# A change to a kernel

A Trainium2 kernel in raw Bass. Each change is traced through the code before it is run; then its result is given, and at the end why.

## The inputs

From the reference program:

~~~python
D_MODEL = 1024
BATCH = 1
SEQ = 256
DEPTH = 1
SB_HEADS = 8
SB_HEAD_DIM = 64
SB_WIDTH = SB_HEADS * SB_HEAD_DIM
SB_BLOCK = 128
POOL_WINDOWS = (2, 4, 8, 16)
POOL_GROUPS = 4
POOL_GROUP_DIM = 64
POOL_WIDTH = POOL_GROUPS * POOL_GROUP_DIM
GM_GROUPS = 4
GM_GROUP_DIM = 64
GM_WIDTH = GM_GROUPS * GM_GROUP_DIM
GM_CHUNK = 128
N_BRANCH = 3
D_FF = 4 * D_MODEL
RMS_EPS = 1e-6
IN_SIZES = (SB_WIDTH, SB_WIDTH, SB_WIDTH, POOL_WIDTH, GM_WIDTH, GM_WIDTH, N_BRANCH * D_MODEL)
D_IN = sum(IN_SIZES)
IN_SPLITS = tuple(int(s) for s in np.cumsum(IN_SIZES)[:-1])
DEPTH_2 = 2
N_MIXERS = 2
N_CONV_LAYERS = (DEPTH_2 + 1) // 2
N_ATTN_LAYERS = DEPTH_2 // 2
N_HEADS = 16
HEAD_DIM = D_MODEL // N_HEADS
MOBA_BLOCK = 256
MOBA_TOP_K = 3
Q_CHUNK = 64
CONV_WIDTH = 31
D_FF_2 = 4 * D_MODEL
N_MOD = 6
EPS = 1e-6
_drawn_inputs = setup_inputs
def setup_inputs(seed=0):
    out = dict(first_inputs(seed))
    for name, value in second_inputs(seed + 1).items():
        if name != "x":
            out[name + "_2"] = value
    return out
def setup_inputs(seed=0):
    import zlib
    import numpy as np
    out = dict(_drawn_inputs(seed))
    spreads = {}
    factors = {'gm_gain': 4.664,
     'b_spatial': 3.01,
     'mix_norm_g_2': 3.805,
     'conv_b_in_2': 8.0,
     'conv_dw_b_2': 8.0,
     'conv_ln_g_2': 4.692,
     'conv_ln_b_2': 8.0,
     'conv_b_out_2': 8.0,
     'attn_q_norm_g_2': 8.0,
     'attn_k_norm_g_2': 8.0}
    for name, (base, spread) in spreads.items():
        noise = np.random.default_rng([zlib.crc32(name.encode()), seed]).standard_normal(out[name].shape)
        drawn = base * np.exp(spread * noise) if base else spread * noise
        out[name] = __import__('jax').numpy.asarray(drawn.astype(out[name].dtype))
    for name, factor in factors.items():
        out[name] = (out[name] * factor).astype(out[name].dtype)
    return out
~~~

## The kernel

This version passes the check below. Parts that the changes do not touch are left out, as marked.

~~~python
from contextlib import ExitStack
import numpy as np
import concourse.bass as bass
from concourse import mybir
ALU = mybir.AluOpType
ACT = mybir.ActivationFunctionType
AX = mybir.AxisListType
F32 = mybir.dt.float32
F32R = mybir.dt.float32r
I32 = mybir.dt.int32
P = 128
SEQ = 256
TT = SEQ // P
D = 1024
KT = D // P
# ... lines 16 to 21 left out
HD = 64
# ... lines 23 to 32 left out
U_OUT = 25
U_MLP = (29, 73, 121)
U_CIN, U_COUT = 61, 69
U_QKV, U_WO = 105, 117
N_UNITS = 153
C_ID, C_ONE, C_TRI, C_M01, C_KEEP, C_NEG, C_DIST, C_END = 0, 128, 256, 384, 512, 640, 768, 1152
PARAMS = {}
# ... lines 40 to 66 left out
def build_kernel(nc, x, w_in, w_pool, pool_scale, gm_gain, w_spatial, b_spatial, w_br_sb, w_br_pool,
# ... lines 68 to 73 left out
    with ctx:
# ... lines 75 to 91 left out
        X = place("X", [P, TT, D])
# ... lines 93 to 97 left out
        modT = place("modT", [P, 96])
        cond = place("cond", [P, 16])
        stat = place("stat", [P, 352])
# ... lines 101 to 105 left out
        big = area("big", 33792)
# ... lines 107 to 109 left out
        ada_raw = ada_area("ada_raw", 0, [P, 2, 4, 512])
        ada_acc = acc_area("ada_acc", 0, [P, 512])
        row_a = row_area("row_a", 0, [P, D])
# ... lines 113 to 120 stand in the diff
        prow = big("prow", 16384, [P, 4, P])
        wsrow = big("wsrow", 18432, [P, 4, P])
        gate = big("gate", 0, [P, 6, TT, 512])
# ... lines 124 to 151 left out
        ps = ctx.enter_context(nc.psum_tensor("ps", [P, 8, 512], F32))
        ident = cst[:, C_ID:C_ID + P]
# ... lines 154 to 159 left out
        def par(name, j=0, n=1):
            at = PARAMS[name][0] + j
            return pcol[:, at:at + n]
        def sem(name):
            return ctx.enter_context(nc.semaphore(name))
# ... lines 165 to 167 left out
        used = sem("used")
# ... lines 169 to 171 left out
        ada_kept = sem("ada_kept")
# ... lines 173 to 183 left out
        pool_chain = sem("pool_chain")
        par_tr = sem("par_tr")
        par_ok = sem("par_ok")
# ... lines 187 to 192 stand in the diff
        tr_done = sem("tr_done")
        hT_hi = sem("hT_hi")
        hT_lo = sem("hT_lo")
        relu_done = sem("relu_done")
# ... lines 197 to 199 left out
        row_bc = sem("row_bc")
        row_kept = sem("row_kept")
# ... lines 202 to 223 left out
        merged = sem("merged")
# ... lines 225 to 248 left out
        ss_post = sem("ss_post")
# ... lines 250 to 260 left out
        def act_step(act, u, i=None, j=None):
            act.wait_ge(used, u + 1)
            if not isinstance(u, int) or u + RING < N_UNITS:
                split_hi(act, u + RING, slot_of(u, j))
        def dve_step(dve, u, j=None):
            if not isinstance(u, int) or u + RING < N_UNITS:
                split_lo(dve, u + RING, slot_of(u, j))
        def slot_of(u, j):
            return (u if j is None else j) % RING
        def load(sp, n, src, j=None):
# ... lines 271 to 274 left out
            sp.dma_start(dst, src).then_inc(raw_landed[slot], 16)
        def rows3(w):
            return w.rearrange("(k p) n -> p k n", p=P)
        def unit_w(pe, u, j, act_h, act_l, k0, bank, first, nk=4):
# ... lines 279 to 282 left out
            for ct in range(UNIT // nk // P):
                o = ps[:, bank + ct // 2, (ct % 2) * SEQ:(ct % 2 + 1) * SEQ]
                c = slice(ct * P, (ct + 1) * P)
                for k in range(nk):
                    mm(pe, o, wh[:, k, c], act_h[:, k0 + k], first and k == 0 and ct % 2 == 0)
                    mm(pe, o, wh[:, k, c], act_l[:, k0 + k])
                    last = mm(pe, o, wl[:, k, c], act_h[:, k0 + k])
# ... lines 290 to 296 stand in the diff
            wl = lo[:, slot].rearrange("p (k n) -> p k n", k=nk)
            parts = UNIT // nk // cols
            for tt in range(TT):
                t = slice(tt * P, (tt + 1) * P)
                for c in range(parts):
                    o = outs(tt, c)
                    n = slice(c * cols, (c + 1) * cols)
                    for k in range(nk):
# ... lines 305 to 328 stand in the diff
                if mod is not None and k % 2:
                    if k > 1:
                        act.wait_ge(hT_lo, 8 * b + k - 1)
                    nc.scalar.activation(lo_tmp[:, 1], tr_bank(k), ACT.Identity, bias=bias(k),
                                         scale=scale(k)).then_inc(hT_full, 1)
                nc.scalar.activation(hTh[:, k], tr_bank(k), ACT.Identity, bias=bias(k),
                                     scale=scale(k)).then_inc(hT_hi, 1)
        def hT_dve(dve, fill, b, scale, bias, mod=None):
            for k in range(KT):
                if k % 2 == 0:
                    dve.wait_ge(hT_hi, 8 * b + k + 2)
                if scale is None:
                    nc.vector.tensor_tensor(hTl[:, k], tr_bank(k), hTh[:, k].bitcast(F32),
                                            ALU.subtract).then_inc(hT_lo, 1)
                elif bias is None:
                    nc.vector.scalar_tensor_tensor(out=hTl[:, k], in0=tr_bank(k), scalar=scale(k),
                                                   in1=hTh[:, k].bitcast(F32), op0=ALU.mult,
                                                   op1=ALU.subtract).then_inc(hT_lo, 1)
                else:
                    if k % 2:
                        dve.wait_ge(hT_full, 4 * mod + k // 2 + 1)
                    else:
                        link(dve, nc.vector.tensor_scalar(lo_tmp[:, 0], tr_bank(k), scale(k), bias(k),
                                                          ALU.mult, ALU.add))
                    nc.vector.tensor_tensor(hTl[:, k], lo_tmp[:, k % 2], hTh[:, k].bitcast(F32),
                                            ALU.subtract).then_inc(hT_lo, 1)
        links = {"dve": 0, "act": 0, "pool": 0}
        def link(dve, ins):
            links["dve"] += 1
            ins.then_inc(dve_chain, 1)
            dve.wait_ge(dve_chain, links["dve"])
        def link_act(act, ins):
            links["act"] += 1
            ins.then_inc(act_chain, 1)
            act.wait_ge(act_chain, links["act"])
        def link_pool(pool, ins):
# ... lines 365 to 371 stand in the diff
            link(dve, nc.vector.tensor_scalar(y.bitcast(I32), y.bitcast(I32), -1.0, RSQRT_MAGIC,
                                              ALU.mult, ALU.add))
            link(dve, nc.vector.tensor_scalar(v, v, -0.5, None, ALU.mult))
            for _ in range(3):
                link(dve, nc.vector.tensor_tensor(a, y, y, ALU.mult))
                link(dve, nc.vector.tensor_tensor(a, a, v, ALU.mult))
# ... lines 378 to 445 stand in the diff
                                 skip_group_check=True)
            def first(c, u, j, chunk):
# ... lines 448 to 458 stand in the diff
                second(0, n + 2, s + 2, 2 * i + (8 * m + 1))
                if m < 2:
# ... lines 461 to 463 left out
                if m < 2:
                    ada_sum(pe, ada_loop(m, i)[1][0])
# ... lines 466 to 472 stand in the diff
                nc.scalar.activation(relu[:], ps[:, 4:6].rearrange("p b n -> p (b n)"),
                                     ACT.Relu).then_inc(relu_done, 1)
            def hi_of(par_, chunk):
                act.wait_ge(sq_done, chunk + 1)
# ... lines 477 to 482 stand in the diff
            hi_of(0, 8 * m)
            def body(u, s, js, chunk):
                for j in js:
                    if j % 4 == 1 and j < len(js) - 1:
                        act.wait_ge(used, u + (j + 1))
                        relu_of(chunk + j // 4)
                    act_step(act, u + j, j=s + j)
                    if j % 4 == 1 and j < len(js) - 1:
# ... lines 491 to 497 stand in the diff
                if free:
                    pool.wait_ge(hid_lo, chunk)
                nc.gpsimd.tensor_tensor(sqr[:], relu[:], relu[:], ALU.mult).then_inc(sq_done, 1)
# ... lines 501 to 505 left out
        ADA_MAP = [[(2, 0, 8), (3, 0, 9)], [(10, 0, 10), (11, 0, 11)], [(22, 1, 10), (23, 1, 11)]]
# ... lines 507 to 513 left out
        def ada_sum(pe, number):
            pe.wait_ge(ada_step, number * 8 + 16)
            pe.wait_ge(ada_kept, number + 1)
            for q in range(4):
                last = nc.tensor.matmul(ps[:, 6, q:q + 1], ada_acc[:, q * P:(q + 1) * P],
                                        ones[:, 0:1], start=True, stop=True)
            last.then_inc(ada_cols, 1)
        def ada_unit(dve, number, h):
            dve.wait_ge(ada_landed[h], number * 16 + 16)
            for k in range(4):
                step = number * 8 + (8 + 4 * h + k)
                w, s = ada_raw[:, h, k], cond[:, 4 * h + k:4 * h + k + 1]
                if h == 0 and k == 0:
                    ins = nc.vector.tensor_scalar(ada_acc[:], w, s, None, ALU.mult)
                else:
                    dve.wait_ge(ada_step, step)
                    ins = nc.vector.scalar_tensor_tensor(out=ada_acc[:], in0=w, scalar=s, in1=ada_acc[:],
                                                         op0=ALU.mult, op1=ALU.add)
# ... lines 532 to 542 stand in the diff
            at = bass.ds(c * 4 + 48 * layer, 4)
            nc.vector.tensor_tensor(modT[:, at], ps[:, 6, 0:4], ada_bT[:, at], ALU.add).then_inc(ada_kept, 1)
        def mlp_dve(dve, m):
            u0 = U_MLP[m]
            def lo_of(par_, chunk):
                dve.wait_ge(hid_hi, chunk + 1)
# ... lines 549 to 554 left out
            def body(u, s, js, chunk, ada):
                for j in js:
                    if ada is not None and j % 2 == 0:
                        ada_unit(dve, ada[j // 4][0], j // 2 % 2)
                    dve_step(dve, u + j, j=s + j)
                    if j % 4 == 1 and j < len(js) - 1:
                        lo_of(1 - j // 4, chunk + j // 4)
                    if ada is not None and j in (3, 7):
                        ada_keep(dve, ada[j // 7])
# ... lines 564 to 570 stand in the diff
            def first(n, j, c, h):
                load(sp, n, v1[:, 4 * h:4 * h + 4, bass.ds(c * 512, 512)], j)
            def second(n, j, c, h):
                load(sp, n, v2[:, bass.ds(c * 4, 4), h * 512:h * 512 + 512], j)
# ... lines 575 to 602 left out
        def mod_shift(layer, vec, k):
            return modT[:, (layer * 6 + vec) * 8 + k:(layer * 6 + vec) * 8 + k + 1]
        def mod_scale(layer, vec, k):
            return mod_shift(layer, vec + 1, k)
# ... lines 607 to 621 left out
        def pair(bank):
            return ps[:, bank:bank + 2]
        def row(v, n=D):
# ... lines 625 to 627 left out
        def _(sp):
# ... lines 629 to 667 left out
            for tt in range(TT):
                sp.wait_ge(x_ver, 2 * 5 + tt + 1)
                sp.dma_start(out[0, tt * P:(tt + 1) * P, :], X[:, tt]).then_inc(out_sem, 16)
            sp.wait_ge(out_sem, 32)
        @block.tensor
        def _(pe):
            pe.wait_ge(par_in, 16 * N_PAR_DMAS)
            pe.wait_ge(cst_in, 16)
            for g, (at, n) in enumerate(((0, N_MISC), (128, 96), (256, 124), (380, 124))):
                nc.tensor.transpose(ps[:, 0, at:at + n], prow[0:n, g], ident[0:n, 0:n])
# ... lines 678 to 684 stand in the diff
                unit_w(pe, 2 * c, None, hTh, hTl, 0, bank, True)
                if c == 0:
                    pe.wait_ge(hT_lo, 8)
# ... lines 688 to 727 left out
            for s in range(12):
# ... lines 729 to 745 left out
                if s == 9:
# ... lines 747 to 751 left out
                    last.then_inc(mix_done, 1)
                    pe.wait_ge(vn_ok, 1)
                    for g4 in range(4):
                        r = slice(HD * (g4 % 2), HD * (g4 % 2) + HD)
                        for tt in range(TT):
                            at = (g4 // 2) * SEQ + tt * P
                            last = mm(pe, ps[r, 6, at:at + P], gv[:, tt, g4 * HD:(g4 + 1) * HD],
                                      wsT[:, g4], True)
                    last.then_inc(mix_done, 1)
            pe.wait_ge(gate_kept, 6)
            pe.wait_ge(o_lo, 6)
            for c in range(2):
                unit_x(pe, U_BR + c, None, hidh, hidl, 0, lambda tt, _, c=c: ps[:, 2 * c + tt], True)
            pe.wait_ge(o_lo, 8)
# ... lines 766 to 801 stand in the diff
                last = mm(pe, ps[:, 4, 0:SEQ], ones, cacc[:, k], k == 0)
            last.then_inc(cs_sum, 1)
            pe.wait_ge(cs_sq, 1)
            for k in range(KT):
# ... lines 806 to 816 stand in the diff
                    pe.wait_ge(qk_kept, c - 1)
                for h in range(2):
                    unit_x(pe, U_QKV + 2 * c + h, None, hTh, hTl, 4 * h,
                           lambda tt, _: ps[:, chunk_bank(c) + tt], h == 0)
            def qk_transposes(src, first):
                pe.wait_ge(qk_n, 1 + first // 4)
                for f in range(4):
                    if first + f >= 2:
                        pe.wait_ge(qk_T, first + f - 1)
                    for k in (2 * f, 2 * f + 1):
                        for tt in range(TT):
                            at = (k % 2) * SEQ + tt * P
                            last = nc.tensor.transpose(ps[:, 6 + f % 2, at:at + P],
                                                       src[:, tt, k * P:(k + 1) * P], ident)
# ... lines 831 to 837 stand in the diff
            qk_transposes(Ks, 4)
            qkv(5)
            pe.wait_ge(row_kept, 3)
            for s in range(PAIRS + 3):
# ... lines 842 to 850 left out
                if 2 <= s < PAIRS + 2:
# ... lines 852 to 857 left out
                    for i in range(2):
                        for q in range(3):
                            c = slice(q * P, (q + 1) * P)
                            last = nc.tensor.transpose(ps[:, 2 + i, c], aS[:, k % 3, i, c], ident)
                    last.then_inc(s_tr, 1)
                if s >= 3:
                    k = s - 3
                    pe.wait_ge(s_pT, k + 1)
                    if k >= 2:
                        pe.wait_ge(hT_lo, 56 + k - 1)
                    for i in range(2):
                        r, v = slice(HD * i, HD * i + HD), slice((2 * k + i) * HD, (2 * k + i + 1) * HD)
                        mm(pe, ps[r, k % 2, 0:SEQ], Vs[:, 0, v], aT[:, k % 2, i, 0:SEQ], True)
# ... lines 871 to 878 stand in the diff
            for name, src in PAR_SRC:
                at, n = PARAMS[name]
# ... lines 881 to 884 left out
                else:
                    v = src.rearrange("a (k p) -> (a k) p", p=P)
                    act.dma_start(prow[at % P:at % P + n, at // P], v).then_inc(par_in, 16)
            act.dma_start(wsrow[:], w_spatial[0].rearrange("g t p -> t g p")).then_inc(par_in, 16)
            act.dma_start(inv[:], inv_count).then_inc(misc_in, 16)
            act.dma_start(gm_row[:], row(gm_gain[0])).then_inc(misc_in, 16)
# ... lines 891 to 942 left out
            for s in range(12):
# ... lines 944 to 955 left out
                if s % 2:
                    g = s // 2
                    nc.scalar.activation(gate[:, g], pair(chunk_bank(g)), ACT.Copy).then_inc(gate_kept, 1)
            act.wait_ge(o_val, 1)
            for k in range(2):
                nc.scalar.activation(hidh[:, 6 + k], gt[:, 0, k * SEQ:(k + 1) * SEQ], ACT.Copy).then_inc(o_hi, 1)
            act.wait_ge(mix_done, 1)
            for k in range(2):
                nc.scalar.activation(hidh[:, 4 + k], ps[:, 5, k * SEQ:(k + 1) * SEQ], ACT.Copy,
                                     scale=par("pool_scale", k)).then_inc(o_hi, 1)
            act.wait_ge(gate_kept, 6)
            for g in range(6):
                nc.scalar.activation(gate[:, g], gate[:, g], ACT.Sigmoid).then_inc(gate_sig, 1)
            for u in range(U_BR, U_OUT):
# ... lines 970 to 990 stand in the diff
                    act_step(act, U_CIN + 2 * c + h)
                for i in range(2):
                    if c >= 2:
# ... lines 994 to 999 stand in the diff
                                 cxc[:].rearrange("p k n -> p (k n)"), ACT.Square).then_inc(cs_sq, 1)
            for k in range(KT):
                act.wait_ge(cs_ln, k + 1)
                nc.scalar.activation(csg[:, k % 2, 0], cxc[:, k], ACT.Sigmoid,
# ... lines 1004 to 1015 stand in the diff
                    act_step(act, U_QKV + 2 * c + h)
                dst = (Qs, Ks, Vs)[c // 2]
                if c < 4:
                    if c:
                        act.wait_ge(qk_ss, c)
                    nc.scalar.activation(qsq[:], pair(chunk_bank(c)), ACT.Square).then_inc(qk_sq, 1)
                nc.scalar.activation(dst[:, :, (c % 2) * 512:(c % 2 + 1) * 512], pair(chunk_bank(c)),
                                     ACT.Copy).then_inc(qk_kept, 1)
            def keep_T(dst, i, first):
                for f in range(4):
                    act.wait_ge(qk_tr, first + f + 1)
                    nc.scalar.activation(dst[:, 2 * f:2 * f + 2].rearrange("p k n -> p (k n)"),
                                         ps[:, 6 + f % 2], ACT.Copy,
# ... lines 1029 to 1034 stand in the diff
            keep_T(kT2, 1, 4)
            keep_qkv(5)
            for s in range(1, PAIRS + 4):
                if s < PAIRS + 1:
                    k = s - 1
                    act.wait_ge(s_max, k + 1)
                    for j, (i, c) in enumerate(softmax_rows):
                        a = aS[:, k % 3, i, c]
                        nc.scalar.activation(a, a, ACT.Exp, scale=SCALE, bias=s_col(k, 4 + j, 1),
                                             accum_out=s_col(k, 8 + j, 1)).then_inc(s_exp, 1)
                if 2 <= s < PAIRS + 2:
# ... lines 1046 to 1048 left out
                        act.wait_ge(s_o, k - 1)
                    nc.scalar.activation(aT[:, k % 2], ps[:, 2:4, 0:384], ACT.Copy).then_inc(s_pT, 1)
                if s >= 4:
# ... lines 1052 to 1061 stand in the diff
            nc.vector.sem_inc(ada_step, 8)
            nc.vector.sem_inc(ada_kept, 1)
            dve.wait_ge(par_tr, 1)
            dve.wait_ge(cst_in, 16)
            for at, n in ((0, N_MISC), (128, 96), (256, 248)):
                link(dve, nc.vector.tensor_copy(pcol[:, at:at + n], ps[:, 0, at:at + n]))
# ... lines 1068 to 1074 stand in the diff
            link(dve, nc.vector.tensor_tensor(cond[:, 0:8], cond[:, 8:16], par("c", 0, 8), ALU.mult))
            for u in range(8):
                if u < 4:
# ... lines 1078 to 1081 left out
                if u == 3:
                    dve.wait_ge(used, 4)
                    nc.vector.tensor_copy(kT[:].rearrange("p k n -> p (k n)"),
                                          pair(2).rearrange("p b n -> p (b n)")).then_inc(kT_kept, 1)
# ... lines 1086 to 1175 left out
            for b in (1, 2):
                dve_step(dve, U_BR + b + 1)
                dve.wait_ge(used, U_BR + b + 2)
                dve.wait_ge(gate_sig, 6)
                for c in range(2):
                    g = gate[:, 2 * b + c]
                    link(dve, nc.vector.tensor_tensor(g, g, pair((4, 0)[b - 1] + 2 * c), ALU.mult))
                    ins = nc.vector.tensor_tensor(gate[:, c], gate[:, c], g, ALU.add)
                    if b == 1:
                        link(dve, ins)
                    else:
                        ins.then_inc(merged, 1)
# ... lines 1188 to 1207 stand in the diff
                for h in range(2):
                    dve_step(dve, U_CIN + 2 * c + h)
                for i in range(2):
                    dve.wait_ge(glu_sig, 2 * c + i + 1)
                    ins = nc.vector.scalar_tensor_tensor(
                        out=u_pad[:, 2 * c + i, PAD:], in0=ps[:, chunk_bank(c), i * SEQ:(i + 1) * SEQ],
                        scalar=par("conv_b_in", 2 * c + i), in1=csg[:, c % 2, i], op0=ALU.add, op1=ALU.mult)
                    ins.then_inc(u_ok, 1)
# ... lines 1216 to 1242 left out
                if k:
                    conv_out_part(dve, k - 1)
            conv_out_part(dve, KT - 1)
# ... lines 1246 to 1256 stand in the diff
                        ada_unit(dve, ADA_QKV[c][0], h)
                    dve_step(dve, U_QKV + 2 * c + h)
                if c < 4:
                    ada_keep(dve, ADA_QKV[c])
                if c < 4:
                    dve.wait_ge(qk_sq, c + 1)
                    nc.vector.tensor_reduce(stat[:, 64 + 16 * c:80 + 16 * c].rearrange("p (t h) -> p t h", t=TT),
                                            qsq[:].rearrange("p t (h d) -> p t h d", d=HD), AX.X,
                                            ALU.add).then_inc(qk_ss, 1)
# ... lines 1266 to 1279 left out
            for s in range(PAIRS + 4):
# ... lines 1281 to 1295 left out
                if 1 <= s < PAIRS + 1:
# ... lines 1297 to 1299 left out
                    for j, c in enumerate(query_tiles):
                        a = aS[:, k % 3, :, c]
                        y = s_col(k, 12 + 2 * j, 2).unsqueeze(2).broadcast_to([P, 2, c.stop - c.start])
                        ins = nc.vector.tensor_tensor(a, a, y, ALU.mult)
                        ins.then_inc(s_p, 1)
                if s >= 4:
                    k = s - 4
                    dve.wait_ge(hT_hi, 56 + k + 1)
# ... lines 1308 to 1317 stand in the diff
            nc.gpsimd.memset(pp[:, :, 0:16], 0.0)
            link_pool(pool, nc.gpsimd.memset(wpd[:], 0.0))
            nc.gpsimd.sem_inc(pad_ok, 1)
            pool.wait_ge(o_lo, 8)
            pool.dma_start(row_a[:], row(g_mix_post[0])).then_inc(row_a_in, 16)
            pool.dma_start(row_b[:], row(g_ff_post[0])).then_inc(row_b_in, 16)
            pool.dma_start(row_c[:], row(conv_b_out_2[0])).then_inc(row_c_in, 16)
            mlp_pool(pool, 0)
            pool.wait_ge(row_kept, 1)
            pool.wait_ge(row_c_in, 16)
            pool.wait_ge(tr_done, 16)
# ... lines 1329 to 1355 left out
~~~

## The check

Each version is built for the chip and then run in the instruction-level simulator with its race detector on. The run must end, and the outputs must be finite and agree with the reference within bounds. A version can fail by a data race, a semaphore race, a deadlock, NaN or inf, wrong values, a read of memory that it has not written, or a refusal by the build. The simulator fills memory that was never written with NaN and refuses most reads of bytes that still belong to an earlier tile.

## Change 1, to the kernel above

~~~diff
--- before.py
+++ after.py
@@ -113,8 +113,9 @@
         row_b = row_area("row_b", 4096, [P, D])
         row_c = row_area("row_c", 8192, [P, D])
         diag_n = big("diag_n", 0, [P, TT, P])
-        junk = big("junk", 8192, [P, D])
-        junk2 = big("junk2", 12288, [P, D])
+        junk_act = big("junk_act", 1024, [P, TT, 2, 512])
+        junk_dve = big("junk_dve", 9216, [P, 512])
+        y_tmp = big("y_tmp", 12288, [P, D])
         relu = big("relu", 16384, [P, 4 * SEQ])
         sqr = big("sqr", 20480, [P, 4 * SEQ])
         lo_tmp = big("lo_tmp", 24576, [P, 2, SEQ])
@@ -187,6 +188,8 @@
         cond_sig = sem("cond_sig")
         mod_ok = sem("mod_ok")
         x_ver = sem("x_ver")
+        x_half = sem("x_half")
+        tile0_done = sem("tile0_done")
         ss_act = sem("ss_act")
         diag_ok = sem("diag_ok")
         hT_full = sem("hT_full")
@@ -290,7 +293,7 @@
             last.then_inc(used, 1)
         def mm(pe, o, lhs, rhs, start=False):
             return nc.tensor.matmul(o, lhs, rhs, start=start, stop=False, skip_group_check=True)
-        def unit_x(pe, u, j, act_h, act_l, k0, outs, first, nk=4, cols=512):
+        def unit_x(pe, u, j, act_h, act_l, k0, outs, first, nk=4, cols=512, final=False):
             slot = slot_of(u, j)
             pe.wait_ge(lo_made, u + 1)
             wh = hi[:, slot].rearrange("p (k n) -> p k n", k=nk)
@@ -305,24 +308,22 @@
                         mm(pe, o, act_h[:, k0 + k, t], wh[:, k, n], first and k == 0)
                         mm(pe, o, act_l[:, k0 + k, t], wh[:, k, n])
                         last = mm(pe, o, act_h[:, k0 + k, t], wl[:, k, n])
+                if final and tt == 0:
+                    last.then_inc(tile0_done, 1)
             last.then_inc(used, 1)
-        def transposes(pe, fill, b, src, ready, diag=None):
-            for wait, value in ready:
-                pe.wait_ge(wait, value)
-            for f in range(4):
-                if f >= 2:
-                    pe.wait_ge(hT_lo, 8 * b + 2 * (f - 2) + 2)
-                for k in (2 * f, 2 * f + 1):
-                    for tt in range(TT):
-                        at = (k % 2) * SEQ + tt * P
-                        o = ps[:, 6 + f % 2, at:at + P]
-                        if diag is None:
-                            last = nc.tensor.transpose(o, src(tt, k), ident)
-                        else:
-                            last = nc.tensor.matmul(o, src(tt, k), diag[:, tt], start=True, stop=True)
-                last.then_inc(tr_done, 1)
+        def transposes(pe, src, ready, diag=None):
+            for tt in range(TT):
+                pe.wait_ge(*ready[tt])
+                for k in range(KT):
+                    o = tr_bank(k)[:, tt * P:(tt + 1) * P]
+                    if diag is None:
+                        last = nc.tensor.transpose(o, src(tt, k), ident)
+                    else:
+                        last = nc.tensor.matmul(o, src(tt, k), diag[:, tt], start=True, stop=True)
+                    if tt == TT - 1 and k % 2:
+                        last.then_inc(tr_done, 1)
         def tr_bank(k):
-            return ps[:, 6 + (k // 2) % 2, (k % 2) * SEQ:(k % 2 + 1) * SEQ]
+            return ps[:, 4 + k // 2, (k % 2) * SEQ:(k % 2 + 1) * SEQ]
         def hT_act(act, fill, b, scale, bias, mod=None):
             for k in range(KT):
                 act.wait_ge(tr_done, 4 * fill + k // 2 + 1)
@@ -365,7 +366,10 @@
             links["pool"] += 1
             ins.then_inc(pool_chain, 1)
             pool.wait_ge(pool_chain, links["pool"])
-        def rsqrt(dve, y, ss, v, a, n):
+        def rsqrt(dve, y, ss, v, a, n, ss2=None):
+            if ss2 is not None:
+                link(dve, nc.vector.tensor_tensor(v, ss, ss2, ALU.add))
+                ss = v
             link(dve, nc.vector.tensor_scalar(v, ss, 1.0 / n, EPS, ALU.mult, ALU.add))
             link(dve, nc.vector.tensor_scalar(y.bitcast(I32), v.bitcast(I32), 1, None,
                                               ALU.logical_shift_right))
@@ -378,68 +382,131 @@
                 link(dve, nc.vector.scalar_tensor_tensor(out=y, in0=a, scalar=1.5, in1=y, op0=ALU.add,
                                                          op1=ALU.mult))
         N_SS, N_Y, N_A, N_V = stat[:, 0:2], stat[:, 8:10], stat[:, 16:18], stat[:, 24:26]
+        def halves(t, tt):
+            return t[:, tt, 0:512], t[:, tt, 512:D]
+        def ss_col(post, c, tt=0, n=1):
+            at = 4 * post + 2 * c + tt
+            return stat[:, at:at + n]
+        def rstd_col(post, tt=0, n=1):
+            at = 8 + 2 * post + tt
+            return stat[:, at:at + n]
+        def rstd(dve, post, tt=0, n=1):
+            at = 2 * post + tt
+            rsqrt(dve, rstd_col(post, tt, n), ss_col(post, 0, tt, n), stat[:, 24 + at:24 + at + n],
+                  stat[:, 16 + at:16 + at + n], D, ss_col(post, 1, tt, n))
         def norm_act(act, norm, fill, b, free, scale, bias, mod=None):
+            def square_x(tt, c):
+                nc.scalar.activation(junk_act[:, tt, c], halves(X, tt)[c], ACT.Square,
+                                     accum_out=ss_col(0, c, tt)).then_inc(ss_act, 1)
             if norm == 0:
                 act.wait_ge(x_in, 16)
-            else:
-                act.wait_ge(x_ver, 2 * norm)
-            nc.scalar.activation(junk[:], X[:, 0], ACT.Square, accum_out=stat[:, 0:1]).then_inc(ss_act, 1)
+            elif norm > 2:
+                act.wait_ge(x_half, 2 * (norm - 2))
+                square_x(0, 0)
+                square_x(1, 0)
+                act.wait_ge(x_ver, 2 * norm - 1)
+                square_x(0, 1)
+            if norm <= 2:
+                if norm:
+                    act.wait_ge(x_ver, 2 * norm - 1)
+                square_x(0, 0)
+                square_x(0, 1)
+                if norm:
+                    act.wait_ge(x_ver, 2 * norm)
+                square_x(1, 0)
             if free:
                 act.wait_ge(used, free)
             hT_act(act, fill, b, scale, bias, mod)
-        def norm_dve(dve, norm, fill, b, scale, bias, mod=None):
+        def diagonal(dve, tt):
+            nc.vector.tensor_scalar(diag_n[:, tt], ident, rstd_col(0, tt), None,
+                                    ALU.mult).then_inc(diag_ok, 1)
+        def square_last(dve):
+            x = halves(X, 1)[1]
+            link(dve, nc.vector.scalar_tensor_tensor(out=junk_dve[:], in0=x, scalar=1.0, in1=x, op0=ALU.mult,
+                                                     op1=ALU.mult, accum_out=ss_col(0, 1, 1)))
+        def norm_dve(dve, norm):
             if norm == 0:
                 dve.wait_ge(x_in, 16)
             else:
                 dve.wait_ge(x_ver, 2 * norm)
-            link(dve, nc.vector.scalar_tensor_tensor(out=junk2[:], in0=X[:, 1], scalar=1.0, in1=X[:, 1],
-                                                     op0=ALU.mult, op1=ALU.mult, accum_out=stat[:, 1:2]))
-            dve.wait_ge(ss_act, norm + 1)
-            rsqrt(dve, N_Y, N_SS, N_V, N_A, D)
+            square_last(dve)
+            dve.wait_ge(ss_act, 3 * norm + 3)
+            rstd(dve, 0, 0, TT)
             for tt in range(TT):
-                nc.vector.tensor_scalar(diag_n[:, tt], ident, stat[:, 8 + tt:9 + tt], None,
-                                        ALU.mult).then_inc(diag_ok, 1)
-            hT_dve(dve, fill, b, scale, bias, mod)
+                diagonal(dve, tt)
         def dve_inc(s, n=1):
             nc.vector.sem_inc(s, n)
-        def norm_pe(pe, norm, fill, b):
-            transposes(pe, fill, b, lambda tt, k: X[:, tt, k * P:(k + 1) * P],
-                       [(diag_ok, 2 * norm + 2)], diag_n)
+        def norm_pe(pe, norm):
+            transposes(pe, lambda tt, k: X[:, tt, k * P:(k + 1) * P],
+                       [(diag_ok, 2 * norm + 1 + tt) for tt in range(TT)], diag_n)
         def y_bank(tt, c):
             return ps[:, 2 * tt + c]
-        def y_full(tt):
-            return ps[:, 2 * tt:2 * tt + 2].rearrange("p b n -> p (b n)")
-        y_tmp = (junk2, sqr)
-        def post_act(act, which, done):
-            act.wait_ge(used, done)
-            for tt in range(TT):
-                nc.scalar.activation((junk, junk2)[tt][:], y_full(tt), ACT.Square,
-                                     accum_out=stat[:, tt:tt + 1]).then_inc(ss_post, 1)
-        def post_dve(dve, which, row):
-            dve.wait_ge(ss_post, 2 * which + 2)
-            rsqrt(dve, N_Y, N_SS, N_V, N_A, D)
-            for tt in range(TT):
-                link(dve, nc.vector.scalar_tensor_tensor(out=y_tmp[tt][:], in0=y_full(tt),
-                                                         scalar=stat[:, 8 + tt:9 + tt], in1=row[:],
-                                                         op0=ALU.mult, op1=ALU.mult))
-                add_x(dve, tt, y_tmp[tt])
-        def add_x(dve, tt, y):
-            ins = nc.vector.tensor_tensor(X[:, tt], X[:, tt], y[:], ALU.add)
-            ins.then_inc(x_ver, 1)
-        def gated_dve(dve, done, row):
-            dve.wait_ge(used, done)
-            for tt in range(TT):
-                link(dve, nc.vector.tensor_tensor(y_tmp[tt][:], y_full(tt), row[:], ALU.mult))
-                add_x(dve, tt, y_tmp[tt])
+        def y_half(tt, c):
+            return halves((y_tmp, sqr)[tt][:].unsqueeze(1), 0)[c]
+        def y_ready(eng, which, last, tt, c):
+            if c == 0:
+                eng.wait_ge(used, last)
+            elif tt == 0:
+                eng.wait_ge(tile0_done, which + 1)
+            else:
+                eng.wait_ge(used, last + 1)
+        QUARTERS = ((0, 0), (1, 0), (0, 1), (1, 1))
+        def post_act(act, which, last):
+            for tt, c in QUARTERS:
+                y_ready(act, which, last, tt, c)
+                nc.scalar.activation(junk_act[:, tt, c], y_bank(tt, c), ACT.Square,
+                                     accum_out=ss_col(1, c, tt)).then_inc(ss_post, 1)
+        def post_dve(dve, which, last, row):
+            for q, (tt, c) in enumerate(QUARTERS):
+                dve.wait_ge(ss_post, 4 * which + q + 1)
+                y_ready(dve, which, last, tt, c)
+                link(dve, nc.vector.tensor_tensor(y_half(tt, c), y_bank(tt, c), row[:, 512 * c:512 * c + 512],
+                                                  ALU.mult))
+                if c:
+                    rstd(dve, 1, tt)
+                    nc.vector.scalar_tensor_tensor(out=X[:, tt], in0=(y_tmp, sqr)[tt][:],
+                                                   scalar=rstd_col(1, tt), in1=X[:, tt], op0=ALU.mult,
+                                                   op1=ALU.add).then_inc(x_ver, 1)
+        def gated_dve(dve, which, last, row, norm=True):
+            for tt, c in QUARTERS:
+                y_ready(dve, which, last, tt, c)
+                y, x = y_half(tt, c), halves(X, tt)[c]
+                link(dve, nc.vector.tensor_tensor(y, y_bank(tt, c), row[:, 512 * c:512 * c + 512], ALU.mult))
+                ins = nc.vector.tensor_tensor(x, x, y, ALU.add)
+                if c == 0:
+                    ins.then_inc(x_half, 1)
+                    dve.wait_ge(x_half, 2 * (which - 2) + tt + 1)
+                    continue
+                ins.then_inc(x_ver, 1)
+                if norm:
+                    if tt:
+                        dve.wait_ge(x_ver, 2 * which + 2)
+                        square_last(dve)
+                    else:
+                        dve.wait_ge(ss_act, 3 * which + 6)
+                    rstd(dve, 0, tt)
+                    diagonal(dve, tt)
+        def gate_row(pe, layer, i):
+            pe.wait_ge(ada_kept, (10, 12, 18, 24)[2 * layer + i] + 1)
+            for k in range(KT):
+                m = layer * 48 + (2, 5)[i] * 8 + k
+                last = nc.tensor.matmul(ps[:, 6 + k // 4, (k % 4) * P:(k % 4 + 1) * P],
+                                        modT[:, m:m + 1].broadcast_to([P, P]), ident,
+                                        start=True, stop=True)
+            last.then_inc(row_bc, 1)
+        def keep_row(act, layer, i):
+            act.wait_ge(row_bc, 2 * layer + i + 1)
+            nc.scalar.activation((row_a, row_b)[i][:], pair(6).rearrange("p b n -> p (b n)"),
+                                 ACT.Copy).then_inc(row_kept, 1)
         def hid(t, c):
             return t[:, 4 * (c % 2):4 * (c % 2) + 4]
         def mlp_pe(pe, m):
             u0 = U_MLP[m]
             pe.wait_ge(hT_lo, 8 * (2, 5, 8)[m] + 4)
-            if m:
-                pe.wait_ge(row_kept, 2 * m)
             unit_w(pe, u0, None, hTh, hTl, 0, 4, True)
             pe.wait_ge(hT_lo, 8 * (2, 5, 8)[m] + 8)
+            if m:
+                gate_row(pe, m - 1, 1)
             unit_w(pe, u0 + 1, None, hTh, hTl, 4, 4, False)
             for b in range(4):
                 nc.tensor.matmul(ps[:, b, 0:2], zero_r[:], zero_r[:, 0:2], start=True, stop=False,
@@ -448,11 +515,13 @@
                 pe.wait_ge(relu_done, chunk)
                 unit_w(pe, u, j, hTh, hTl, 0, 4, True)
                 unit_w(pe, u + 1, j + 1, hTh, hTl, 4, 4, False)
-            def second(par_, u, j, chunk):
+            def second(par_, u, j, chunk, final=False):
                 pe.wait_ge(hid_lo, chunk)
                 for h in range(2):
                     unit_x(pe, u + h, j + h, hid(hidh, par_), hid(hidl, par_), 0,
-                           lambda tt, c, h=h: y_bank(tt, h), False)
+                           lambda tt, c, h=h: y_bank(tt, h), False, final=final and h == 1)
+            if m:
+                pe.wait_ge(row_kept, 2 * m)
             with nc.tensor.Fori(0, 3, 1) as i:
                 n, s = 8 * i + (u0 + 2), u0 + 2
                 first(1, n, s, 2 * i + (8 * m + 1))
@@ -466,7 +535,7 @@
             n = u0 + 26
             first(7, n, n, 8 * m + 7)
             second(0, n + 2, n + 2, 8 * m + 7)
-            second(1, n + 4, n + 4, 8 * m + 8)
+            second(1, n + 4, n + 4, 8 * m + 8, True)
         def mlp_act(act, m):
             u0 = U_MLP[m]
             def relu_of(chunk):
@@ -477,6 +546,8 @@
                 nc.scalar.activation(hid(hidh, par_).rearrange("p k n -> p (k n)"), sqr[:],
                                      ACT.Copy).then_inc(hid_hi, 1)
             act_step(act, u0)
+            if m:
+                keep_row(act, m - 1, 1)
             act.wait_ge(used, u0 + 2)
             relu_of(8 * m)
             act_step(act, u0 + 1)
@@ -491,7 +562,7 @@
                         hi_of(1 - j // 4, chunk + j // 4)
             with nc.scalar.Fori(0, 3, 1) as i:
                 body(8 * i + (u0 + 2), u0 + 2, range(8), 2 * i + (8 * m + 1))
-            body(u0 + 26, u0 + 26, range(6) if m < 2 else range(3), 8 * m + 7)
+            body(u0 + 26, u0 + 26, range(4) if m < 2 else range(3), 8 * m + 7)
         def mlp_pool(pool, m):
             def square(chunk, free):
                 pool.wait_ge(relu_done, chunk + 1)
@@ -532,11 +603,11 @@
                 ins.then_inc(ada_step, 1)
         def map_dve(dve, first, m):
             for j in range(4):
-                chunk = ADA_MAP[m][j // 2]
-                ada_unit(dve, chunk[0], j % 2)
-                dve_step(dve, first + j)
+                ada_unit(dve, ADA_MAP[m][j // 2][0], j % 2)
+                if j < 2:
+                    dve_step(dve, first + j)
                 if j % 2:
-                    ada_keep(dve, chunk)
+                    ada_keep(dve, ADA_MAP[m][j // 2])
         def ada_keep(dve, chunk):
             number, layer, c = chunk
             dve.wait_ge(ada_cols, number + 1)
@@ -564,7 +635,7 @@
             with nc.vector.Fori(0, 3, 1) as i:
                 body(8 * i + (u0 + 2), u0 + 2, range(8), 2 * i + (8 * m + 1),
                      ada_loop(m, i) if m < 2 else None)
-            body(u0 + 26, u0 + 26, range(6) if m < 2 else range(3), 8 * m + 7, None)
+            body(u0 + 26, u0 + 26, range(4) if m < 2 else range(3), 8 * m + 7, None)
         def mlp_sp(sp, m, w1, w2, ada_free):
             u0 = U_MLP[m]
             v1, v2 = rows3(w1), rows3(w2)
@@ -678,7 +749,7 @@
             for g in range(4):
                 last = nc.tensor.transpose(ps[:, 1, g * P:(g + 1) * P], wsrow[:, g], ident)
             last.then_inc(par_tr, 1)
-            norm_pe(pe, 0, 0, 0)
+            norm_pe(pe, 0)
             for c, bank in ((0, 0), (1, 2)):
                 if c == 0:
                     pe.wait_ge(hT_lo, 4)
@@ -766,36 +837,29 @@
             unit_x(pe, U_BR + 2, None, hidh, hidl, 4, lambda tt, c: ps[:, 4 + 2 * c + tt], True, nk=2)
             pe.wait_ge(br_done, 2)
             unit_x(pe, U_BR + 3, None, hidh, hidl, 6, lambda tt, c: ps[:, 2 * c + tt], True, nk=2)
-            transposes(pe, 1, 1, lambda tt, k: gate[:, k // 4, tt, (k % 4) * P:(k % 4 + 1) * P],
-                       [(merged, 2)])
+            transposes(pe, lambda tt, k: gate[:, k // 4, tt, (k % 4) * P:(k % 4 + 1) * P],
+                       [(merged, 2)] * TT)
             def square(first, b, m, whole=False):
                 for c in range(2):
                     for h in range(2):
                         if c == 0:
                             pe.wait_ge(hT_lo, 8 * b + (8 if whole else 4 * h + 4))
                         unit_x(pe, first + 2 * c + h, None, hTh, hTl, 4 * h,
-                               lambda tt, _, c=c: y_bank(tt, c), h == 0)
-                    ada_sum(pe, ADA_MAP[m][c][0])
+                               lambda tt, _, c=c: y_bank(tt, c), h == 0, final=c == 1 and h == 1)
+                        if h == 1 - c:
+                            ada_sum(pe, ADA_MAP[m][c][0])
             square(U_OUT, 1, 0)
-            norm_pe(pe, 1, 2, 2)
+            norm_pe(pe, 1)
             mlp_pe(pe, 0)
-            def gate_row(layer, i):
-                pe.wait_ge(relu_done, 8 * layer + 8)
-                pe.wait_ge(ada_kept, (10, 12, 18, 24)[2 * layer + i] + 1)
-                for k in range(KT):
-                    m = layer * 48 + (2, 5)[i] * 8 + k
-                    last = nc.tensor.matmul(ps[:, 4 + k // 4, (k % 4) * P:(k % 4 + 1) * P],
-                                            modT[:, m:m + 1].broadcast_to([P, P]), ident,
-                                            start=True, stop=True)
-                last.then_inc(row_bc, 1)
-            gate_row(0, 0)
-            norm_pe(pe, 2, 3, 3)
+            norm_pe(pe, 2)
             pe.wait_ge(hT_lo, 32)
             for c in range(4):
                 if c >= 2:
                     pe.wait_ge(u_ok, 2 * (c - 1))
                 for h in range(2):
                     unit_w(pe, U_CIN + 2 * c + h, None, hTh, hTl, 0, chunk_bank(c) + h, True, nk=8)
+                if c == 0:
+                    gate_row(pe, 0, 0)
             pe.wait_ge(conv_ok, 1)
             pe.wait_ge(row_kept, 1)
             for k in range(KT):
@@ -806,11 +870,9 @@
                 last = mm(pe, ps[:, 5, 0:SEQ], ones, cacc[:, k], k == 0)
             last.then_inc(cs_sum, 1)
             square(U_COUT, 4, 1)
-            norm_pe(pe, 3, 4, 5)
-            gate_row(0, 1)
+            norm_pe(pe, 3)
             mlp_pe(pe, 1)
-            gate_row(1, 0)
-            norm_pe(pe, 4, 5, 6)
+            norm_pe(pe, 4)
             pe.wait_ge(hT_lo, 56)
             def qkv(c):
                 if c >= 2:
@@ -831,7 +893,12 @@
                     last.then_inc(qk_tr, 1)
             for c in range(4):
                 qkv(c)
+                if c == 1:
+                    pe.wait_ge(row_kept, 3)
                 ada_sum(pe, ADA_QKV[c][0])
+                if c == 0:
+                    pe.wait_ge(ada_kept, 18 + 2)
+                    gate_row(pe, 1, 0)
             pe.wait_ge(ada_kept, 22 + 1)
             qk_transposes(Qs, 0)
             qkv(4)
@@ -871,8 +938,7 @@
                         last = mm(pe, ps[r, k % 2, P:SEQ], Vs[:, 1, v], aT[:, k % 2, i, SEQ:384])
                     last.then_inc(s_o, 1)
             square(U_WO, 7, 2, True)
-            norm_pe(pe, 5, 6, 8)
-            gate_row(1, 1)
+            norm_pe(pe, 5)
             mlp_pe(pe, 2)
         @block.scalar
         def _(act):
@@ -970,21 +1036,20 @@
                 act_step(act, u)
             act.wait_ge(used, U_BR)
             hT_act(act, 1, 1, lambda k: 1.0, lambda k: 0.0)
-            for u in range(U_OUT, U_OUT + 4):
+            for u in range(U_OUT, U_OUT + 2):
                 act_step(act, u)
-            post_act(act, 0, U_OUT + 4)
+            post_act(act, 0, U_OUT + 3)
             norm_act(act, 1, 2, 2, U_OUT + 4, lambda k: par("g_ff_pre", k), lambda k: 0.0)
+            for u in range(U_OUT + 2, U_OUT + 4):
+                act_step(act, u)
             mlp_act(act, 0)
-            post_act(act, 1, U_MLP[0] + 32)
-            def keep_row(layer, i):
-                act.wait_ge(row_bc, 2 * layer + i + 1)
-                nc.scalar.activation((row_a, row_b)[i][:], pair(4).rearrange("p b n -> p (b n)"),
-                                     ACT.Copy).then_inc(row_kept, 1)
+            post_act(act, 1, U_MLP[0] + 31)
             def mod_norm(norm, fill, b, free, layer, vec):
                 act.wait_ge(mod_ok, norm - 1)
                 norm_act(act, norm, fill, b, free, lambda k: mod_scale(layer, vec, k),
                          lambda k: mod_shift(layer, vec, k), mod=norm - 2)
-            keep_row(0, 0)
+                for u in (free - 2, free - 1):
+                    act_step(act, u)
             mod_norm(2, 3, 3, U_CIN, 0, 0)
             for c in range(4):
                 for h in range(2):
@@ -994,6 +1059,8 @@
                         act.wait_ge(u_ok, 2 * (c - 2) + i + 1)
                     nc.scalar.activation(csg[:, c % 2, i], ps[:, chunk_bank(c) + 1, i * SEQ:(i + 1) * SEQ],
                                          ACT.Sigmoid, bias=par("conv_b_in", 8 + 2 * c + i)).then_inc(glu_sig, 1)
+                if c == 0:
+                    keep_row(act, 0, 0)
             act.wait_ge(cs_xc, 1)
             act.wait_ge(cs_sum, 1)
             nc.scalar.activation(cacc[:].rearrange("p k n -> p (k n)"),
@@ -1004,12 +1071,10 @@
                                      bias=par("conv_ln_b", k)).then_inc(cs_sig, 1)
                 act.wait_ge(cs_y, k + 1)
                 nc.scalar.activation(hTh[:, k], cxc[:, k], ACT.Copy).then_inc(hT_hi, 1)
-            for u in range(U_COUT, U_COUT + 4):
+            for u in range(U_COUT, U_COUT + 2):
                 act_step(act, u)
             mod_norm(3, 4, 5, U_COUT + 4, 0, 3)
-            keep_row(0, 1)
             mlp_act(act, 1)
-            keep_row(1, 0)
             mod_norm(4, 5, 6, U_QKV, 1, 0)
             def keep_qkv(c):
                 for h in range(2):
@@ -1029,6 +1094,8 @@
                                          scale=qk_gain[:, i:i + 1]).then_inc(qk_T, 1)
             for c in range(4):
                 keep_qkv(c)
+                if c == 0:
+                    keep_row(act, 1, 0)
             act.wait_ge(qk_gain_in, 64)
             keep_T(qT2, 0, 0)
             keep_qkv(4)
@@ -1052,10 +1119,9 @@
                     k = s - 4
                     act.wait_ge(s_o, k + 1)
                     nc.scalar.activation(hTh[:, k], ps[:, k % 2, 0:SEQ], ACT.Copy).then_inc(hT_hi, 1)
-            for u in range(U_WO, U_WO + 4):
+            for u in range(U_WO, U_WO + 2):
                 act_step(act, u)
             mod_norm(5, 6, 8, U_WO + 4, 1, 3)
-            keep_row(1, 1)
             mlp_act(act, 2)
         @block.vector
         def _(dve):
@@ -1068,7 +1134,8 @@
             for g in range(4):
                 link(dve, nc.vector.tensor_tensor(wsT[:, g], ps[:, 1, g * P:(g + 1) * P], keep, ALU.mult))
             dve_inc(par_ok)
-            norm_dve(dve, 0, 0, 0, lambda k: par("g_mix_pre", k), None)
+            norm_dve(dve, 0)
+            hT_dve(dve, 0, 0, lambda k: par("g_mix_pre", k), None)
             for n in range(RING):
                 split_lo(dve, n, n)
             dve.wait_ge(cond_sig, 1)
@@ -1188,20 +1255,28 @@
             hT_dve(dve, 1, 1, None, None)
             map_dve(dve, U_OUT, 0)
             dve.wait_ge(row_a_in, 16)
-            post_dve(dve, 0, row_a)
-            norm_dve(dve, 1, 2, 2, lambda k: par("g_ff_pre", k), None)
+            post_dve(dve, 0, U_OUT + 3, row_a)
+            norm_dve(dve, 1)
+            hT_dve(dve, 2, 2, lambda k: par("g_ff_pre", k), None)
+            for u in range(U_OUT + 2, U_OUT + 4):
+                dve_step(dve, u)
             mlp_dve(dve, 0)
             dve.wait_ge(row_b_in, 16)
-            post_dve(dve, 1, row_b)
-            def mod_norm(norm, fill, b, layer, vec):
+            def mod_scales(layer, vec):
                 sc = (layer * 6 + vec + 1) * 8
                 g = par("mix_g" if vec == 0 else "mlp_g", 8 * layer, 8)
                 link(dve, nc.vector.scalar_tensor_tensor(out=modT[:, sc:sc + 8], in0=modT[:, sc:sc + 8],
                                                          scalar=1.0, in1=g, op0=ALU.add, op1=ALU.mult))
                 dve_inc(mod_ok)
-                norm_dve(dve, norm, fill, b, lambda k: mod_scale(layer, vec, k),
-                         lambda k: mod_shift(layer, vec, k), mod=norm - 2)
-            mod_norm(2, 3, 3, 0, 0)
+            def mod_hT(fill, b, layer, vec, last):
+                hT_dve(dve, fill, b, lambda k: mod_scale(layer, vec, k),
+                       lambda k: mod_shift(layer, vec, k), mod=fill - 3)
+                for u in (last - 1, last):
+                    dve_step(dve, u)
+            mod_scales(0, 0)
+            post_dve(dve, 1, U_MLP[0] + 31, row_b)
+            norm_dve(dve, 2)
+            mod_hT(3, 3, 0, 0, U_MLP[0] + 31)
             dve.wait_ge(tr_done, 16)
             link(dve, nc.vector.memset(u_pad[:, :, 0:PAD], 0.0))
             for c in range(4):
@@ -1246,11 +1321,14 @@
             map_dve(dve, U_COUT, 1)
             dve.wait_ge(pool_x, 1)
             dve.wait_ge(row_kept, 1)
-            gated_dve(dve, U_COUT + 4, row_a)
-            mod_norm(3, 4, 5, 0, 3)
+            mod_scales(0, 3)
+            gated_dve(dve, 2, U_COUT + 3, row_a)
+            mod_hT(4, 5, 0, 3, U_COUT + 3)
             mlp_dve(dve, 1)
-            gated_dve(dve, U_MLP[1] + 32, row_b)
-            mod_norm(4, 5, 6, 1, 0)
+            mod_scales(1, 0)
+            dve.wait_ge(row_kept, 2)
+            gated_dve(dve, 3, U_MLP[1] + 31, row_b)
+            mod_hT(5, 6, 1, 0, U_MLP[1] + 31)
             for c in range(6):
                 for h in range(2):
                     if c < 4:
@@ -1308,10 +1386,13 @@
                     nc.vector.tensor_tensor(hTl[:, k], ps[:, k % 2, 0:SEQ], hTh[:, k].bitcast(F32),
                                             ALU.subtract).then_inc(hT_lo, 1)
             map_dve(dve, U_WO, 2)
-            gated_dve(dve, U_WO + 4, row_a)
-            mod_norm(5, 6, 8, 1, 3)
+            mod_scales(1, 3)
+            dve.wait_ge(row_kept, 3)
+            gated_dve(dve, 4, U_WO + 3, row_a)
+            mod_hT(6, 8, 1, 3, U_WO + 3)
             mlp_dve(dve, 2)
-            gated_dve(dve, U_MLP[2] + 32, row_b)
+            dve.wait_ge(row_kept, 4)
+            gated_dve(dve, 5, U_MLP[2] + 31, row_b, norm=False)
         @block.gpsimd
         def _(pool):
             nc.gpsimd.memset(zero_r[:].bitcast(F32), 0.0)
~~~

### Trace

1. The hunks, in order.
- `junk`, `junk2` give way to `junk_act` (big 1024–9216), `junk_dve` (9216–11264), `y_tmp` (12288–16384).
- New semaphores `x_half`, `tile0_done`.
- `unit_x` gains `final`, which increments `tile0_done` after tile 0.
- `transposes` runs tile-outer into banks 4–7 (`tr_bank`); its `hT_lo` waits go.
- `rsqrt` sums two half sums; `norm_*`, `post_*`, `gated_dve` work by quarters; `stat` columns 0–11, 16–19, 24–27.
- `gate_row` and `keep_row` move to banks 6–7.
- `mlp_pe` calls `gate_row` after unit `u0`; the `row_kept` wait moves before the loop.
- `mlp_act`, `mlp_dve`, `map_dve` defer the last two splits.
- The PE, ACT and DVE streams are reordered; `ada_sum` moves to `h == 1 - c`; the `relu_done` wait in `gate_row` goes.

2. `tile0_done`. It rises once per `square` and once per MLP, so the order is square0, mlp0, square1, mlp1, square2, mlp2, giving 1 to 6. `y_ready` waits `which + 1` with `which` = 0 to 5. Each wait is met by its own increment. In `final` units tile 0's `last` and tile 1's `last` are different matmuls, so each carries one increment.

3. Do readers of the y banks overlap PE's writes? `y_bank(tt, c)` = 2tt + c. With `last` = 28, quarters with c = 0 wait `used >= 28`, so units 25–27 are done. In `square`, unit 28 (c = 1, h = 1) writes banks 1 and 3; banks 0 and 2 were finished by unit 26. In the MLP the final `second` writes banks 0, 2 in unit u0+30 and banks 1, 3 in u0+31; `used >= u0+31` covers u0+30. Bank 1 follows `tile0_done`, bank 3 follows `used >= last + 1`. The Trainium skill, "PSUM — Partial Sum Buffer", states that matmuls complete in program order and that two engines on one bank collide even as readers. In `post_dve` quarter q waits `ss_post >= 4*which + q + 1`, so ACT's read of that bank is over; ACT's later quarters use other banks. No collision arises here.

4. `ss_act` and `x_half` counts. Every `norm_act` issues three squares: norm 0, 1, 2 give (0,0), (0,1), (1,0); norm above 2 gives (0,0), (1,0), (0,1). `norm_dve(n)` waits 3n+3 = 3, 6, 9. `gated_dve(2)` waits 12, the total after norm 3; `which` = 3, 4 wait 15, 18. `x_half` reaches 2 in `gated_dve(2)`, and norm 3 waits 2·1 = 2. ACT's (0,1) waits `x_ver >= 5`, which DVE raises just before waiting on 12. `diag_ok` gives 2n+1, 2n+2 per norm. The counts agree and form no cycle.

5. `junk_act` is written by `post_act` and again by `norm_act`. For tile 0: `ss_post >= 3` → DVE → `x_ver >= 1` → ACT. For (1,0): `x_ver >= 2` follows `ss_post >= 4`. `stat` columns 0–3 (norm) and 4–7 (post) are disjoint. `y_tmp` is rewritten after linked `rstd` steps of a later norm. These chains hold.

6. Banks 4–5 under the new transposes. Fill 1 waits `merged >= 2`, after DVE's reads of `pair(4)` and `pair(6)` in the b = 1 trip. After an MLP, the last `relu_of` read precedes `hid_lo`, which the final `second` waits on. Later `unit_w(u0, bank 4)` waits `hT_lo >= 8b+4`, covering k = 0–3, which are banks 4–5; ACT's reads precede through `hT_hi`. `gate_row` in `mlp_pe` follows `hT_lo >= 8b+8`, covering banks 6–7. In `hT_dve`, k = 0 waits `hT_hi >= 8b+2`, so ACT has left bank 4. This step closes.

7. `ada_sum` moved to `h == 1 - c`; it writes `ps[:, 6, q]`. In `square(U_OUT, 1, 0)` the first call follows c = 0, h = 1, after `hT_lo >= 16`, so fill 1's bank 6 is read out. The second call (number 3, after unit 27) waits `ada_kept >= 4`. On DVE, `map_dve` runs units and keeps without waiting on units 27, 28: `ada_keep(2)` at j = 1, `ada_keep(3)` at j = 3. Norm transposes into bank 6 follow `diag_ok`, issued on DVE after linked steps that come after `ada_keep`. The dependencies run forward.

8. Bank 6 after `gate_row`. In `mlp_pe(1)` the loop's `ada_sum` follows `row_kept >= 2`. In qkv, c = 0: `ada_sum(ADA_QKV[0])`, `ada_kept >= 20`, `gate_row(1,0)`; c = 1 waits `row_kept >= 3`. `ADA_MAP` uses 2, 3, 10, 11, 22, 23, MLP loops take 4–9 and 12–17, which leaves 18–21 for qkv; keeping 18 brings `ada_kept` to 20 with the same +2 offset that `ada_sum` shows (number 3 waits 4 after keeping 2). `gate_row(0,1)` needs 13, reached after keep 11; `(1,1)` needs 25, after keep 23. `chunk_bank` is left out, so whether a conv or qkv chunk uses banks 6–7 is not traced.

9. Deferred splits: is there a cycle? `act_step(u)` splits unit u + RING. For square0, steps 27 and 28 now follow `hT_act` of norm 1; they make units 27+RING and 28+RING. PE needs them only from the MLP, after the norm transposes, provided RING ≥ 2. `split_lo` counts keep order on DVE: 25, 26, then 27, 28, then the MLP. MLP tail: `range(4)` handles u0+26..29; with len 4, j = 1 still gives the relu, and j = 5 gave none before. `mod_norm` steps free−2, free−1: 59, 60 for `U_CIN` = 61, matching `mod_hT` with `last` = 60; 71, 72; 103, 104; 119, 120. In `mlp_act(1)`, `keep_row` follows `act_step(73)`; PE's `gate_row` needs only unit 73 and `hT_lo`, both reachable. No unit is lost or doubled.

10. Overwrites of `row_a` and `row_b` by ACT. `keep_row(0,0)` writes `row_a` after `row_bc >= 1`; DVE last read it in `post_dve(0)`, far upstream of `hT_lo >= 32`. The pool waits `row_kept >= 1` and DVE waits `pool_x`; `keep_row(0,0)` now comes after conv chunk 0, needing `ada_kept >= 11`, reached in MLP 0. The pool's later lines are left out. `keep_row(0,1)` overwrites `row_b` after `post_dve(1)`; `(1,0)` after `gated_dve(2)`; `(1,1)` after `gated_dve(3)`. Each new `dve.wait_ge(row_kept, 2/3/4)` guards the read.

11. `mod_scales` earlier. (0,0) writes columns 8–15 (chunks 2, 3 of layer 0); (0,3) columns 32–39, chunks 8, 9 from numbers 2, 3; (1,3) columns 80–87, kept by qkv or earlier. All keeps stand earlier in DVE's stream. Before, the in-place update followed linked `post_dve` steps; now (0,0) follows MLP tail steps `dve_step` and `lo_of`. The Trainium skill, "VectorE: DVE Perf Modes", warns that a same-engine read after write needs a semaphore or an intervening op. (0,3) follows `ada_keep(11)` directly, but that keep writes columns 44–47; (1,3) follows keep 23, columns 92–95. The bytes differ. For (0,0) and (1,0) the keeps' `ada_kept` increments were waited on by PE before later `used` increments that ScalarE waits on before it raises the `hid_hi` that DVE waits on in the tail's `lo_of`; `split_lo` is left out.

12. Aliases in `big`. `prow` and `wsrow` share bytes with `relu`, outside the new areas. `gate` spans 0–24576; `post_act(0)` writes `junk_act` after `used >= 28`, when fill 1's transposes have completed in PE order. `diag_n` ends at 1024.

13. Values. `post_dve` forms (y·row)·rstd + X, equal to the earlier product up to rounding. `rsqrt` adds halves into `v` and then scales in place. Each STT has at most one PSUM input. The output DMA waits `x_ver` 11, 12; the c = 0 halves are ordered by the `x_half` self-wait.

14. Weighing. No traced access lacks an order, and all counts match. The riskiest new access is `gate_row(pe, 1, 0)` writing bank 6 between two `ada_sum` uses, closed by `pe.wait_ge(ada_kept, 18 + 2)` before it and `pe.wait_ge(row_kept, 3)` after it. The remaining exposure is a race in untraced conv or pool lines. The forecast is a pass.

Verdict before the run: it passes the check (chance of passing: 62 in 100).

### Result

The version passed the check.

## Why change 1 passed

A near version deadlocked:

~~~text
DeadlockException: Deadlock detected!
simulate(): machine quiescent with 48 timeline(s) still parked — deadlock:
  core 0 I-1754: parked on SemWait { wait: SyncWait { sync_type: semaphore, id: 132, ant_name: Some("diag_ok"), wait_mode: sem_ge_imm, wait_value: Some(3), wait_reg: None }, receive_overhead_ns: 29 }
  core 0 I-5274: parked on SemWait { wait: SyncWait { sync_type: semaphore, id: 128, ant_name: Some("x_ver"), wait_mode: sem_ge_imm, wait_value: Some(1), wait_reg: None }, receive_overhead_ns: 8 }
[cut]
~~~

From that version to this one:

~~~diff
--- before.py
+++ after.py
@@ -847,6 +847,6 @@
                         unit_x(pe, first + 2 * c + h, None, hTh, hTl, 4 * h,
                                lambda tt, _, c=c: y_bank(tt, c), h == 0, final=c == 1 and h == 1)
-                    if h == 1 - c:
-                        ada_sum(pe, ADA_MAP[m][c][0])
+                        if h == 1 - c:
+                            ada_sum(pe, ADA_MAP[m][c][0])
             square(U_OUT, 1, 0)
             norm_pe(pe, 1)
~~~

The tightest place is the handshake between `ada_sum` on TensorE and `ada_keep` on VectorE inside `square`. The rule comes from the code: `ada_keep` waits `ada_cols >= number + 1`, the printed increment of `ada_cols` is in `ada_sum`, so every chunk that `map_dve` keeps needs its own `ada_sum`. The line `if h == 1 - c:` stands inside the `h` loop, so it fires twice per `square`: at c = 0, h = 1 (number 2, after unit 26) and at c = 1, h = 0 (number 3, after unit 27). `map_dve` then finishes, `post_dve` raises `x_ver`, and `norm_dve` raises `diag_ok`.

In the near version the test stood after the `h` loop, where `h` is always 1, so it held for c = 0 alone and number 3 was never summed. VectorE then likely parked in `ada_keep` on `ada_cols >= 4`; its line is not in the printed message. The printed waits fit what lies downstream: I-1754 on `diag_ok` ≥ 3 is `norm_pe(pe, 1)` (2·1 + 1 + 0), and I-5274 on `x_ver` ≥ 1 is likely ScalarE's `act.wait_ge(x_ver, 2 * norm - 1)` for norm 1. The kernel before the change called `ada_sum` unconditionally once per `c`. The pass is the simulator's; the chip is not run.

The trace in hindsight. The forecast was right. Step 7 decided it: it counted both `ada_sum` calls in `square` and matched them to the keeps in `map_dve`.

Step 9 has one false claim: "PE's `gate_row` needs only unit 73 and `hT_lo`". It also waits `ada_kept >= 13`, as step 8 recorded; keep 11 supplies that, so no cycle follows. Step 7 is loose in saying that `map_dve` keeps "without waiting on units 27, 28": `ada_keep` for number 3 waits `ada_cols >= 4`, which TensorE raises only after unit 27. Only unit 28 is not waited on, and the order still runs forward.

Left-out lines carried parts of steps 6 (`hid_lo` chain), 8 (numbers 4–9, 12–17 and 18–21 inferred; `chunk_bank`), 9 (`RING`), 10 (pool lines) and 11 (`split_lo`, the source of columns 80–87). The run settles, for the simulator, the open doubts on `chunk_bank` against banks 6–7 and on the conv and pool lines.

To carry over. When a call that increments a semaphore is moved under a condition on loop indices, list the index pairs at which it fires at its actual indentation and match that count to the consumer's waits. After an inner loop ends, its index holds only its last value.
